# A change to a kernel

A Trainium2 kernel in Tile. Each change is traced through the code before it is run; then its result is given, and at the end why.

## The inputs

From the reference program:

~~~python
D_MODEL = 1024
BATCH = 1
SEQ = 512
DEPTH = 2
N_RET_HEADS = 4
RET_HEAD_DIM = 128
RET_WIDTH = N_RET_HEADS * RET_HEAD_DIM
POOL_WINDOWS = (2, 4, 8, 16)
POOL_GROUP_DIM = 128
POOL_WIDTH = len(POOL_WINDOWS) * POOL_GROUP_DIM
MIX_WIDTH = RET_WIDTH + POOL_WIDTH
IN_WIDTH = 4 * RET_WIDTH + POOL_WIDTH
CHUNK = 128
ROPE_BASE = 10000.0
CONV_WIDTH = 31
D_FF = -(-8 * D_MODEL // (3 * 256)) * 256
EPS = 1e-6
N_EVEN = (DEPTH + 1) // 2
N_ODD = DEPTH // 2
kernel_name = "retention_pool_conformer_hybrid"
_drawn_inputs = setup_inputs
def setup_inputs(seed: int = 0) -> dict:
    key = jax.random.key(seed)
    ks = jax.random.split(key, 24)
    f32 = jnp.float32
    def dense(k, shape, fan_in):
        return jax.random.normal(k, shape, f32) * (fan_in ** -0.5)
    def gain(k, shape):
        return 1.0 + 0.05 * jax.random.normal(k, shape, f32)
    def bias(k, shape):
        return 0.01 * jax.random.normal(k, shape, f32)
    return {
        "x": jax.random.normal(ks[0], (BATCH, SEQ, D_MODEL), f32),
        "positions": jnp.broadcast_to(jnp.arange(SEQ, dtype=jnp.int32), (BATCH, SEQ)),
        "mixer_norm_g": gain(ks[1], (DEPTH, D_MODEL)),
        "ffn_norm_g": gain(ks[2], (DEPTH, D_MODEL)),
        "final_norm_g": gain(ks[3], (D_MODEL,)),
        "ret_w_in": dense(ks[4], (N_EVEN, D_MODEL, IN_WIDTH), D_MODEL),
        "ret_norm_g": gain(ks[5], (N_EVEN, RET_WIDTH)),
        "pool_w": dense(ks[6], (N_EVEN, len(POOL_WINDOWS), POOL_GROUP_DIM, POOL_GROUP_DIM), POOL_GROUP_DIM),
        "pool_scale": gain(ks[7], (N_EVEN, POOL_WIDTH)),
        "mix_w_out": dense(ks[8], (N_EVEN, MIX_WIDTH, D_MODEL), MIX_WIDTH),
        "conv_w_pw1": dense(ks[9], (N_ODD, D_MODEL, 2 * D_MODEL), D_MODEL),
        "conv_b_pw1": bias(ks[10], (N_ODD, 2 * D_MODEL)),
        "conv_w_dw": dense(ks[11], (N_ODD, CONV_WIDTH, D_MODEL), CONV_WIDTH),
        "conv_b_dw": bias(ks[12], (N_ODD, D_MODEL)),
        "conv_ln_g": gain(ks[13], (N_ODD, D_MODEL)),
        "conv_ln_b": bias(ks[14], (N_ODD, D_MODEL)),
        "conv_w_pw2": dense(ks[15], (N_ODD, D_MODEL, D_MODEL), D_MODEL),
        "conv_b_pw2": bias(ks[16], (N_ODD, D_MODEL)),
        "ffn_w_gate": dense(ks[17], (DEPTH, D_MODEL, D_FF), D_MODEL),
        "ffn_w_up": dense(ks[18], (DEPTH, D_MODEL, D_FF), D_MODEL),
        "ffn_w_down": dense(ks[19], (DEPTH, D_FF, D_MODEL), D_FF),
    }
def setup_inputs(seed=0):
    import zlib
    import numpy as np
    out = dict(_drawn_inputs(seed))
    spreads = {}
    factors = {'ret_norm_g': 2.747,
     'conv_b_pw1': 8.0,
     'conv_b_dw': 6.593,
     'conv_ln_b': 22.095,
     'conv_b_pw2': 8.0,
     'pool_scale': 2.719,
     'conv_ln_g': 3.551}
    for name, (base, spread) in spreads.items():
        noise = np.random.default_rng([zlib.crc32(name.encode()), seed]).standard_normal(out[name].shape)
        drawn = base * np.exp(spread * noise) if base else spread * noise
        out[name] = __import__('jax').numpy.asarray(drawn.astype(out[name].dtype))
    for name, factor in factors.items():
        out[name] = (out[name] * factor).astype(out[name].dtype)
    return out
~~~

## The kernel

This version passes the check below. Parts that the changes do not touch are left out, as marked.

~~~python
import itertools
from contextlib import ExitStack
import numpy as np
import concourse.bass as bass
import concourse.tile as tile
from concourse import mybir
from concourse._compat import with_exitstack
F32 = mybir.dt.float32
F32R = mybir.dt.float32r
I32 = mybir.dt.int32
AF = mybir.ActivationFunctionType
ALU = mybir.AluOpType
PSUM = bass.MemoryType.PSUM
P = 128
D = 1024
S = 512
KT = D // P
NT = S // P
H = 4
DFF = 2816
FT = DFF // P
FH = FT // 2
NSTD = 4
GROUPS = [range(h + i, h + j) for h in (0, FH) for i, j in ((0, 3), (3, 7), (7, 11))]
CW = 31
EPS = 1e-6
CHUNK = 2048
AHEAD = 1
WARM = 10
FULL = slice(0, S)
NDVE = 3
HALVES = (slice(0, S // 2), slice(S // 2, S))
_VEC = {}
# ... lines 34 to 38 left out
NVEC = _at
_CON = {}
# ... lines 41 to 44 left out
NCON = _at
TWO_PI = 6.283185307179586476925286766559
S1 = 2048.0
MAGIC = 12582912.0
# ... lines 49 to 68 left out
def trunk(ctx: ExitStack, tc: tile.TileContext, a: dict):
    nc = tc.nc
    const = ctx.enter_context(tc.tile_pool(name="const", bufs=1))
    sm = ctx.enter_context(tc.tile_pool(name="sm", bufs=2))
    res = ctx.enter_context(tc.tile_pool(name="res", bufs=1))
    wp = ctx.enter_context(tc.tile_pool(name="wp", bufs=AHEAD + 1))
    xp = ctx.enter_context(tc.tile_pool(name="xp", bufs=1))
    wk = ctx.enter_context(tc.tile_pool(name="wk", bufs=2))
    pmm = ctx.enter_context(tc.tile_pool(name="pmm", bufs=3, space=PSUM))
    paux = ctx.enter_context(tc.tile_pool(name="paux", bufs=2, space=PSUM))
    vec = const.tile([P, NVEC], F32, name="vec")
    con = const.tile([P, NCON], F32, name="con")
    vg = const.tile([P, KT], F32, name="vg")
    def V(name, i=0, n=1):
        o, _ = _VEC[name]
        return vec[:, o + i:o + i + n]
    def C(name, i=0, n=None):
        o, w = _CON[name]
        return con[:, o + i:o + i + (w if n is None else n)]
    warm = sm.tile([P, 1], F32, tag="warm", name="warm", bufs=1)
# ... lines 89 to 93 left out
    zero = wk.tile([P, S], mybir.dt.bfloat16, tag="act", name="zero")
    nc.vector.memset(zero, 0.0)
    idle = paux.tile([P, S], F32, tag="aux", name="ps_idle")
# ... lines 97 to 111 left out
    CUT = [[slice(256 * i, 256 * j) for i, j in zip(at, at[1:])] for at in (range(KT + 1), (0, 1, 3, 5, KT))]
    def start_load():
# ... lines 114 to 118 left out
        if i != 1:
            raw = wp.tile([P, CHUNK], F32, tag="wr", name=f"wr{i}", bufs=AHEAD + 1)
        if i == 0:
            for k in range(KT):
# ... lines 123 to 125 left out
                if k == 0:
                    raws[1] = wp.tile([P, CHUNK], F32, tag="wr", name="wr1", bufs=AHEAD + 1)
# ... lines 128 to 140 left out
    BESIDE = (48, 16)
    def split_tiles(i, beside=False):
        t = wp.tile([P, P + 2 * CHUNK], F32R, tag=f"w{i % 2}", name=f"w{i}", bufs=1)
        at = [P + n * CHUNK - (BESIDE[n] if beside else 0) for n in range(2)]
        return [t[:, x:x + CHUNK] for x in at]
# ... lines 146 to 167 left out
    def first_chunks():
        loads = [split_load(), split_load()]
        for n in (0, 1):
            next(loads[n])
        for load in loads:
            for _ in load:
                pass
        state["used"] = 2
        return [ready.pop(("w_qk", j)) for j in range(2)]
    def chunk(name, j, ahead=AHEAD):
        i = state["used"]
        assert plan[i][:2] == (name, j), (plan[i], name, j)
        state["used"] += 1
        while state["next"] <= min(i + ahead, len(plan) - 1):
            for _ in split_load():
                pass
        return ready.pop((name, j))
    def mm3(out, wh, wl, xh, xl, start, stop):
        nc.tensor.matmul(out, lhsT=wh, rhs=xh, start=start, stop=False)
        nc.tensor.matmul(out, lhsT=wh, rhs=xl, start=False, stop=False)
        nc.tensor.matmul(out, lhsT=wl, rhs=xh, start=False, stop=stop)
    def feature_major(ps, wh, wl, xh, xl, cols=FULL, between={}, ks=range(KT)):
        for k in ks:
            if k in between:
                between[k]()
            for i in range(2):
                c = slice(i * P, (i + 1) * P)
                mm3(ps[:, i, cols], wh[:, k, c], wl[:, k, c], xh[k][:, cols], xl[k][:, cols], k == 0, k == KT - 1)
    def high_first(ps, wh, wl, xh, xl, cols, ks, k0=0):
        for low in range(2):
            for k in ks:
                for i in range(2):
                    c = slice(i * P, (i + 1) * P)
                    o = ps[:, i, cols]
                    if low:
                        nc.tensor.matmul(o, lhsT=wh[:, k - k0, c], rhs=xl[k][:, cols], start=False, stop=k == KT - 1)
                    else:
                        nc.tensor.matmul(o, lhsT=wh[:, k - k0, c], rhs=xh[k][:, cols], start=k == 0, stop=False)
                        nc.tensor.matmul(o, lhsT=wl[:, k - k0, c], rhs=xh[k][:, cols], start=False, stop=False)
    def split_scaled(h, l, src, scale):
        nc.scalar.activation(h, src, AF.Identity, scale=scale)
        nc.vector.scalar_tensor_tensor(l, src, scale, h.bitcast(F32), ALU.mult, ALU.subtract)
    def split(h, l, src):
        nc.scalar.copy(h, src)
        nc.vector.tensor_tensor(l, src, h.bitcast(F32), ALU.subtract)
    X = res.tile([P, KT, S], F32, name="X")
# ... lines 214 to 217 left out
    def norm_input(k, gain, acc, pool=None):
        pool = pool or xp
        xgh[k] = pool.tile([P, S], F32R, tag=f"xgh{k}", name=f"xgh{k}")
        xgl[k] = pool.tile([P, S], F32R, tag=f"xgl{k}", name=f"xgl{k}")
        split_scaled(xgh[k], xgl[k], X[:, k, :], gain)
        if acc is not None:
            square(k, acc)
    def square(k, acc):
        if k == 0:
            nc.scalar.activation(acc, X[:, 0, :], AF.Square)
        else:
            sq = wk.tile([P, S], F32, tag="sq", name=f"sq{k}")
            nc.scalar.activation(sq, X[:, k, :], AF.Square)
            nc.vector.tensor_tensor(acc, acc, sq, ALU.add)
    def rsqrt(hv, n, tag, pool=None):
        pool = pool or sm
        y = pool.tile([P, n], F32, tag=f"rs_y{tag}", name="rs_y")
        t = pool.tile([P, n], F32, tag=f"rs_t{tag}", name="rs_t")
        half = pool.tile([P, n], I32, tag=f"rs_i{tag}", name="rs_i")
        nc.vector.tensor_single_scalar(half, hv.bitcast(I32), 1, ALU.logical_shift_right)
        nc.vector.tensor_scalar(y.bitcast(I32), half, -1.0, float(0x5F3759DF - (1 << 22) - (1 << 31)), ALU.mult, ALU.add)
        for _ in range(3):
            nc.vector.tensor_tensor(t, y, y, ALU.mult)
            nc.vector.tensor_tensor(t, t, hv, ALU.mult)
            nc.vector.scalar_tensor_tensor(y, t, 1.5, y, ALU.subtract, ALU.mult)
        return y
    def token_sums(acc, cols=FULL):
        ps = paux.tile([P, S], F32, tag="aux", name="ps_ms")
        n = (cols.stop - cols.start) // P
        for t in range(n):
            at = cols.start + t * P
            nc.tensor.matmul(ps[:, t:t + 1], lhsT=acc[:, at:at + P], rhs=ones, start=True, stop=True)
        return ps[:, :n]
    def spread(v, name, out=None):
        n = v.shape[1]
        ps = paux.tile([P, S], F32, tag="aux", name=f"ps_{name}")
        for t in range(n):
            nc.tensor.matmul(ps[:, t * P:(t + 1) * P], lhsT=v[:, t:t + 1].to_broadcast([P, P]),
                             rhs=ident, start=True, stop=True)
        if out is None:
            out = wk.tile([P, n * P], F32, tag=f"bc_{name}", name=f"bc_{name}", bufs=1)
        nc.scalar.copy(out, ps[:, :n * P])
        return out
    def inv_rms(acc):
        v = sm.tile([P, NT], F32, tag="ms", name="ms")
        nc.vector.tensor_scalar(v, token_sums(acc), 0.5 / D, 0.5 * EPS, ALU.mult, ALU.add)
        return rsqrt(v, NT, "a4")
    def new_acc():
        return wk.tile([P, S], F32, tag="acc", name="acc", bufs=1)
    def pair(name):
        return pmm.tile([P, 2, S], F32, tag="mm", name=name)
# ... lines 269 to 283 left out
    def both(ap):
        return ap.unsqueeze(1).to_broadcast([P, 2, S])
    def mixer():
        nonlocal xin
        with ExitStack() as m:
            mx = m.enter_context(tc.tile_pool(name="mx", bufs=1, reuse_waits="tile"))
# ... lines 290 to 292 left out
            HP, HS = P // 2, S // 2
            posi = mx.tile([P, HS], I32, tag="u", name="posi")
# ... lines 295 to 297 left out
            qk = [xp.tile([P, S], F32, tag=f"xgh{i}", name=f"qk{i}") for i in range(8)]
# ... lines 299 to 311 left out
            ang = mx.tile([P, HS], F32, tag="win", name="ang", bufs=2)
            kq = mx.tile([P, HS], F32, tag="win", name="kq", bufs=2)
            cosr = mx.tile([P, S], F32, name="cosr")
            sinr = mx.tile([P, S], F32, name="sinr")
# ... lines 316 to 333 left out
            for j in range(4):
# ... lines 335 to 337 left out
                for i in range(2):
                    q = qk[2 * j + i]
                    b = wk.tile([P, S], F32, tag="act", name="rot")
# ... lines 341 to 345 left out
            dec = mx.tile([P, H, S], F32, name="dec")
            nc.sync.dma_start(dec, a["dec"].rearrange("h p s -> p h s"))
            pw = wk.tile([P, 4, P], F32, tag="gu", name="pw")
            pwh = mx.tile([P, 4, P], F32R, name="pwh")
            pwl = mx.tile([P, 4, P], F32R, name="pwl")
# ... lines 351 to 354 left out
            for g in range(4):
                mh[4 + g] = mx.tile([P, S], F32R, name=f"mh{4 + g}")
                ml[4 + g] = mx.tile([P, S], F32R, name=f"ml{4 + g}")
            def pool_group(gi, ps):
                w = (2, 4, 8, 16)[gi]
                u = mx.tile([P, P + S], F32, tag="u", name="u")[:, :16 + S]
# ... lines 361 to 363 left out
                while d < w:
                    nxt = mx.tile([P, P + S], F32, tag="win", name="win", bufs=2)[:, :16 + S]
# ... lines 366 to 368 left out
                y = wk.tile([P, S], F32, tag="act", name="y")
# ... lines 370 to 372 left out
                yh = mx.tile([P, S], F32R, tag="yh", name="yh")
                yl = mx.tile([P, S], F32R, tag="yl", name="yl")
                split(yh, yl, y)
                po = paux.tile([P, S], F32, tag="aux", name=f"ps_p{gi}")
# ... lines 377 to 402 left out
            def parts(h):
                qkp[h] = []
                for i, src in enumerate((qk[h], qk[4 + h])):
                    if h % 2 == 0:
                        h_, l_ = [xp.tile([P, S], F32R, tag=f"xgl{4 + 2 * i + n}", name=f"qk{n}_{h}") for n in range(2)]
                    elif i:
                        h_, l_ = [mx.tile([P, S], F32R, tag=t, name=f"k{t}{h}") for t in ("yh", "yl")]
                    else:
                        h_, l_ = [mx.tile([P, P + S], F32R, tag="win", name=f"q{n}_{h}", bufs=2)[:, :S] for n in range(2)]
                    split(h_, l_, src)
                    qkp[h] += [h_, l_]
            def scores(h):
                qh, ql, kh, kl = qkp.pop(h)
                sT = []
                for j in range(NT):
                    n = S - j * P
                    ps = paux.tile([P, S], F32, tag="aux", name=f"ps_s{h}{j}")
# ... lines 420 to 424 left out
                    s = mx.tile([P, n], F32, tag=f"sT{j}", name=f"sT{h}{j}", bufs=2)
# ... lines 426 to 431 left out
            v = [xp.tile([P, S], F32, tag=f"xgl{t}", name=f"v{t}") for t in range(NT)]
# ... lines 433 to 445 left out
            ret = [xp.tile([P, S], F32, tag=f"xgl{t}", name=f"ret{t}") for t in range(NT)]
            st = mx.tile([P, NT * H, 6], F32, name="st")
            ag = mx.tile([P, NT * H, 2], F32, name="ag")
# ... lines 449 to 457 left out
            var = mx.tile([P, NT * H], F32, name="var")
# ... lines 459 to 464 left out
            def gate(t, ps):
                sg = xp.tile([P, S], F32, tag=f"xgl{4 + t}", name=f"sg{t}")
                nc.scalar.activation(sg, ps, AF.Silu, scale=rtok[:, t:t + 1])
                nc.vector.tensor_tensor(ret[t], ret[t], sg, ALU.mult)
# ... lines 469 to 471 left out
            def turned(k):
                pt = paux.tile([P, S], F32, tag="aux", name=f"ps_t{k}")
                for t in range(NT):
                    nc.tensor.transpose(pt[:, t * P:(t + 1) * P], ret[t][:, k * P:(k + 1) * P], ident)
                mh[k] = mx.tile([P, S], F32R, tag=f"xgh{k}", name=f"mh{k}")
                ml[k] = mx.tile([P, S], F32R, tag=f"xgl{k}", name=f"ml{k}")
                split_scaled(mh[k], ml[k], pt, V("ret_g", k))
# ... lines 479 to 493 left out
    def ffn(layer, acc, gain):
        with tc.tile_pool(name=f"fx{layer}", bufs=1, reuse_waits="tile") as fx, \
                tc.tile_pool(name=f"fl{layer}", bufs=1, reuse_waits="tile") as fl, \
                tc.tile_pool(name=f"fh{layer}", bufs=1, reuse_waits="tile") as fh, \
                tc.tile_pool(name=f"fe{layer}", bufs=1, reuse_waits="tile") as fe, \
                tc.tile_pool(name=f"ff{layer}", bufs=1, reuse_waits="tile") as ff, \
                tc.manual_schedule(engines={mybir.EngineType.PE, mybir.EngineType.DVE, mybir.EngineType.Activation}):
            for pool, n in ((fe, P - BESIDE[0]), (ff, BESIDE[0] - BESIDE[1])):
                gap = pool.tile([P, n], F32, tag="gap", name=f"gap{layer}")
                nc.vector.memset(gap[:1, :1], 0.0)
            return ffn_in(layer, acc, gain, fx, fl, fh, fe, ff)
    def ffn_in(layer, acc, gain, fx, fl, fh, fe, ff):
        A, B = HALVES
        HS = S // 2
        Q = 4 * P
# ... lines 509 to 515 left out
        def load_gu(f):
            if NSTD <= f < FT:
                raw_g[f] = wp.tile([P, CHUNK], F32, tag="wr", name=f"wg{layer}_{f}", bufs=AHEAD + 1)
                nc.sync.dma_start(raw_g[f], a[f"w_gu{layer}"][f])
        def load_dn(s):
            if s >= len(steps):
                return
            n, j = steps[s]
            k = len(GROUPS[n]) * P
            half, at = GROUPS[n][0] // FH, GROUPS[n][0] % FH * P
            raw_d[s] = fx.tile([P, 2, 4 * P], F32, tag="dr", name=f"dr{layer}_{s}", bufs=2)
            for i in range(2):
                nc.sync.dma_start(raw_d[s][:, i, :k], a[f"w_dn{layer}"][8 * half + 2 * j + i][:, at:at + k])
        def block(t, half, r):
            return t.rearrange("p (h k r c) -> p h k r c", h=2, k=4, r=2)[:, half, :, r, :]
        def plain_parts(f):
            raw = raw_g[f].rearrange("p (k r c) -> p k r c", k=8, r=2)
            for at, k in ((slice(0, 8), slice(0, 2 * Q)), (slice(4, 8), slice(2 * Q, 3 * Q))):
                yield raw[:, at, 0 if k.start == 0 else 1, :], k
        def three(ap):
            return ap.rearrange("p (k c) -> p k c", c=P)
        def plain_hi(f):
            if f >= FT:
                return
            if f % 2 == NSTD % 2:
                t = [q.tile([P, 3 * Q], F32R, tag=g, name=f"{g}{layer}_{f}") for q, g in ((fe, "eh"), (ff, "el"))]
            else:
                t = [x[:, :3 * Q] for x in split_tiles(base + NSTD - 1, True)]
            plain[f] = t
            for raw, c in plain_parts(f):
                nc.scalar.copy(three(t[0][:, c]), raw)
        def plain_lo(f):
            if f < FT:
                h, l = plain[f]
                for raw, c in plain_parts(f):
                    nc.vector.tensor_tensor(three(l[:, c]), raw, three(h[:, c].bitcast(F32)), ALU.subtract)
        def add_up(f):
            if f < FT:
                a11, a21, a12, a22 = [block(raw_g[f], half, r) for half in range(2) for r in range(2)]
                for o, i in ((a22, a21), (a21, a11), (a11, a22), (a12, a11)):
                    nc.vector.tensor_tensor(o, o, i, ALU.add)
        SUMS = {1: (1, 1), 2: (0, 0), 3: (0, 1), 4: (1, 0)}
        def sums_hi(f, i):
            if f >= FT:
                return
            if f not in sums:
                sums[f] = split_tiles(base + NSTD, True)
            nc.scalar.copy(block(sums[f][0], *SUMS[i]), block(raw_g[f], *SUMS[i]))
        def sums_lo(f):
            if f < FT:
                h, l = sums[f]
                nc.vector.tensor_tensor(l, raw_g[f], h.bitcast(F32), ALU.subtract)
        def dn_tiles(s):
            if s in dn or s >= len(steps):
                return
            late = s >= FT - first and (s - FT + first) % 2 == 0
            if layer and s >= len(steps) - 2:
                dn[s] = split_tiles(base + s, True)
            elif late:
                dn[s] = [q.tile([P, 3 * Q], F32R, tag=g, name=f"{g}{layer}d{s}")[:, i:i + 2 * Q]
                         for q, g, i in zip((fe, ff), ("eh", "el"), BESIDE)]
            else:
                dn[s] = [fx.tile([P, 2 * Q], F32R, tag=g, name=f"{g}{layer}d{s}") for g in ("dh", "dl")]
        def dn_part(t, s):
            return t[:, :4 * 2 * P].rearrange("p (i c) -> p i c", i=2)[:, :, :len(GROUPS[steps[s][0]]) * P]
        def dn_hi(s, i):
            if s < len(steps):
                dn_tiles(s)
                nc.scalar.copy(dn_part(dn[s][0], s)[:, i, :], dn_part(raw_d[s].rearrange("p i c -> p (i c)"), s)[:, i, :])
        def dn_lo(s):
            if s < len(steps):
                h, l = [dn_part(x, s) for x in dn[s]]
                nc.vector.tensor_tensor(l, dn_part(raw_d[s].rearrange("p i c -> p (i c)"), s), h.bitcast(F32),
                                        ALU.subtract)
        def weights(s):
            for i in range(2):
                dn_hi(s, i)
            dn_lo(s)
            load_dn(s + 2)
        th, tl, t4 = [None] * 4, [None] * 4, []
        xg, xr = {}, {}
        def scaled(k):
            xg[k] = wk.tile([P, 4, HS], F32, tag="gu", name=f"xg{k}")
            for i in range(2):
                nc.scalar.activation(xg[k][:, 2 * i:2 * i + 2, :], X[:, k + 4 * i, :].rearrange("p (h t) -> p h t", h=2),
                                     AF.Identity, scale=V("ffn_g", 8 * layer + k + 4 * i))
        def combined(k):
            g, r = xg[k], fx.tile([P, 3, HS], F32, tag="xr", name=f"xr{k}")
# ... lines 604 to 607 left out
            if k % 2 == 0:
                t4.append(fx.tile([P, 2, HS], F32, tag="hl", name=f"t4_{k}", bufs=8))
            nc.vector.scalar_tensor_tensor(t4[k // 2][:, k % 2, :], r[:, 1, :], -1.0, b21, ALU.mult, ALU.subtract)
            th[k] = fh.tile([P, 3 * HS], F32R, tag=f"th{k}", name=f"th{layer}_{k}")
            tl[k] = fl.tile([P, 3 * HS], F32R, tag=f"tl{k}", name=f"tl{layer}_{k}")
            xr[k] = r.rearrange("p b t -> p (b t)")
            nc.scalar.copy(th[k], xr[k])
        def combined_lo(k):
            nc.vector.tensor_tensor(tl[k], xr[k], th[k].bitcast(F32), ALU.subtract)
        def last_operand():
            for k in range(4):
                split(xgh[k][:, B], xgl[k][:, B], t4[k // 2][:, k % 2, :])
        def product(out, w, xs, first):
            h, l = w
            for k in range(4):
                xh, xl = xs(k)
                for n, (u, v) in enumerate(((h, xh), (h, xl), (l, xh))):
                    nc.tensor.matmul(out, lhsT=u[:, k, :], rhs=v, start=first and k == 0 and n == 0,
                                     stop=k == 3 and n == 2, skip_group_check=True)
        def plain_of(f, i):
            return [three(x)[:, 4 * i:4 * i + 4, :] for x in plain[f]]
        def sum_of(f, i):
            return [block(x, *SUMS[i]) for x in sums[f]]
        def whole(k0, cols):
            return lambda k: (xgh[k0 + k][:, cols], xgl[k0 + k][:, cols])
        def part(i):
            s = slice(i * HS, (i + 1) * HS)
            return lambda k: (th[k][:, s], tl[k][:, s])
        def store_hidden(f, s, t, sign=None):
            if sign is None:
                nc.vector.tensor_tensor(s, s, t, ALU.mult)
            else:
                nc.vector.scalar_tensor_tensor(s, s, sign, t, ALU.mult, ALU.mult)
            hh[f] = fx.tile([P, S], F32R, tag="hh", name=f"hh{f}", bufs=8)
            hl[f] = fx.tile([P, S], F32R, tag="hl", name=f"hl{f}", bufs=8)
            nc.scalar.copy(hh[f], s)
            return lambda: nc.vector.tensor_tensor(hl[f], s, hh[f].bitcast(F32), ALU.subtract)
        def hidden(f, ps):
            t = wk.tile([P, 2, S], F32, tag="gu", name="gu")
            s = wk.tile([P, S], F32, tag="act", name="act")
            nc.vector.tensor_tensor(t, ps, both(row["rb"]), ALU.mult)
            nc.scalar.activation(s, t[:, 0, :], AF.Silu)
            yield
            rest = store_hidden(f, s, t[:, 1, :], -1.0)
            yield
            rest()
            yield
        def down(ps, s, i, ks, cols=FULL, out=None):
            n, j = steps[s]
            g = GROUPS[n]
            wh, wl = [dn_part(x, s)[:, i, :].rearrange("p (k c) -> p k c", c=P) for x in dn[s]]
            for k in ks:
                mm3(ps[:, i, cols] if out is None else out, wh[:, k, :], wl[:, k, :], hh[g[k]][:, cols],
                    hl[g[k]][:, cols], k == 0, k == len(g) - 1)
        def piece(s):
            ps = pair(f"ps_dn{s}")
            for i in range(2):
                down(ps, s, i, range(len(GROUPS[steps[s][0]])))
            return ps
        def add_piece(s, ps, *args):
            add_residual(steps[s][1], ps, *args, sign=ALU.subtract)
        def cycle(f, before):
            s = f - first
            x, y = [pair(f"ps_{n}{f}")[:, 0, :HS] for n in "xy"]
            z = paux.tile([P, S], F32, tag="aux", name=f"ps_z{f}")[:, :HS]
            sn = [wk.tile([P, 2, HS], F32, tag="sq", name=f"sn{i}") for i in range(2)]
            g = wk.tile([P, 2, S], F32, tag="gu", name="gu")
            sil = wk.tile([P, S], F32, tag="act", name="act")
# ... lines 676 to 773 left out
        before = lambda: add_piece(0, p0)
# ... lines 775 to 780 left out
        before = lambda: add_piece(s0 - 1, ps)
# ... lines 782 to 797 left out
    def finish(s0, before, steps, acc, weights, piece, add_piece, down):
        A, B = HALVES
        HS = S // 2
        pts, stats = {}, {}
        def squared(k, cols):
            sq = wk.tile([P, cols.stop - cols.start], F32, tag="sq", name="sqf")
            nc.scalar.activation(sq, X[:, k, cols], AF.Square)
            return sq
        def add_squares(sq, cols):
            nc.vector.tensor_tensor(acc[:, cols], acc[:, cols], sq, ALU.add)
        def gains(ks, cols):
            for k in ks:
                nc.scalar.activation(X[:, k, cols], X[:, k, cols], AF.Identity, scale=V("fin_g", k))
        def half_piece(ps, s, i, cols):
            down(ps, s, i, range(4), cols, ps[:, i, :])
        def bank(ps):
            return ps.rearrange("p (i t) -> p i t", i=2)
        def tail_add(ps, s, cols, tiles=(0, 1)):
            j = 2 * steps[s][1]
            x = X[:, j + tiles[0]:j + tiles[-1] + 1, cols]
            nc.vector.tensor_tensor(x, x, ps[:, tiles[0]:tiles[-1] + 1, :], ALU.subtract)
        def turn(t, ks):
            if t not in pts:
                pts[t] = pair(f"ps_x{t}")
            for k in ks:
                nc.tensor.transpose(pts[t][:, k // 4, k % 4 * P:(k % 4 + 1) * P], X[:, k, t * P:(t + 1) * P], ident)
        def sums(cols, parts, first=True, last=True):
            if first:
                stats[cols.start] = paux.tile([P, S], F32, tag="aux", name="ps_fs")
            for t in range(2):
                for n, src in enumerate(parts):
                    nc.tensor.matmul(stats[cols.start][:, t:t + 1], lhsT=src[:, t * P:(t + 1) * P], rhs=ones,
                                     start=first and n == 0 and t == 0, stop=last and n == len(parts) - 1, skip_group_check=True)
        def row_rsqrt(cols):
            v = sm.tile([P, 2], F32, tag="ms2", name="ms")
            nc.vector.tensor_scalar(v, stats[cols.start][:, :2], 0.5 / D, 0.5 * EPS, ALU.mult, ALU.add)
            return rsqrt(v, 2, "a2")
        def scale_row(t, i, r, vector):
            o = wk.tile([P, S], F32, tag=("act", "gu")[vector], name="o")
            src, r = pts[t][:, i, :], r[:, t % 2:t % 2 + 1]
            if vector:
                nc.vector.tensor_scalar_mul(o, src, r)
            else:
                nc.scalar.mul(o, src, r)
            nc.sync.dma_start(a["out"][t * P:(t + 1) * P, i * S:(i + 1) * S], o)
# ... lines 843 to 849 left out
        nc.scalar.activation(acc, X[:, 0, :], AF.Square)
        add_squares(squared(1, FULL), FULL)
        pa = bank(pair("ps_ta")[:, 0, :])
        half_piece(pa, s0 + 2, 0, A)
        half_piece(pa, s0 + 2, 1, A)
        add_piece(s0 + 1, pss[1])
        add_squares(squared(2, FULL), FULL)
        sq = squared(3, FULL)
        tail_add(pa, s0 + 2, A)
        add_squares(sq, FULL)
        for k in (4, 5):
            add_squares(squared(k, A), A)
        gains((0, 1), FULL)
        pc = bank(paux.tile([P, S], F32, tag="aux", name="ps_tc"))
        half_piece(pc, s0 + 3, 0, A)
# ... lines 865 to 869 left out
        half_piece(pb, s0 + 2, 1, B)
        gains((2, 3), FULL)
        gains((4, 5, 6, 7), A)
        sums(A, [acc[:, A]] + sqa)
# ... lines 874 to 877 left out
        pd = [bank(paux.tile([P, S], F32, tag="aux", name=f"ps_td{i}")) for i in range(2)]
# ... lines 879 to 905 left out
    def conv(acc):
        with ExitStack() as m:
            cx = m.enter_context(tc.tile_pool(name="cx", bufs=1, reuse_waits="tile"))
            cw = m.enter_context(tc.tile_pool(name="cw", bufs=2, reuse_waits="tile"))
            W = CW + S
            HS = S // 2
            d = cx.tile([P, KT, S], F32, name="d")
            zf = [cx.tile([P, 4 * S], F32, tag=f"zl{i}", name=f"zf{i}") for i in range(2)]
            zls = [None] * KT
            zh = cx.tile([P, KT, S], F32R, name="zh")
            dsum = new_acc()
            mus = cx.tile([P, S], F32, name="mus")
            lrs = cx.tile([P, S], F32, name="lrs")
            us, Rs, dgs = {}, {}, {}
            def gated(j, ps, cols, between=lambda: None):
                n = cols.stop - cols.start
                if j not in us:
                    us[j] = zf[0][:, :W] if j == 2 else cw.tile([P, W], F32, tag="uv" if j < 2 else "u", name=f"u{j}")
                    nc.vector.memset(us[j][:, :CW], 0.0)
                t = wk.tile([P, 2, n], F32, tag="gu", name="gu")
                s = wk.tile([P, n], F32, tag="act", name="act")
                nc.vector.tensor_tensor(t, ps[:, :, cols], rb[:, cols].unsqueeze(1).to_broadcast([P, 2, n]), ALU.mult)
                nc.scalar.activation(s, t[:, 1, :], AF.Sigmoid, bias=V("b_pw1", 8 + j))
                between()
                nc.vector.scalar_tensor_tensor(us[j][:, CW + cols.start:CW + cols.stop], t[:, 0, :], V("b_pw1", j), s,
                                               ALU.add, ALU.mult)
            def to_rows(j, cols):
                if j not in Rs:
                    Rs[j] = (cw.tile([P, 4, 28 + S], F32, tag="R", name=f"R{j}") if j != 5 else
                             zh.rearrange("p k t -> p (k t)")[:, :4 * (28 + S)].bitcast(F32)
                             .rearrange("p (i t) -> p i t", i=4))
                lo, hi = cols.start + 28 if cols.start else 0, cols.stop + 28
                for q in range(4):
                    nc.sync.dma_start(Rs[j][32 * q:32 * q + 32, :, lo:hi],
                                      us[j][:, q + lo:q + hi])
            def diagonals(j):
                if j < 5:
                    dgs[j] = cw.tile([P, 4, 8, 32], F32, tag="dg", name=f"dg{j}")
                else:
                    t, at = {5: (0, 1024), 6: (1, 0), 7: (1, 1024)}[j]
                    dgs[j] = zf[t][:, at:at + 1024].rearrange("p (i g c) -> p i g c", i=4, g=8)
                nc.gpsimd.tensor_tensor(
                    dgs[j].rearrange("p i g c -> p (i g) c"),
                    V("dw", 32 * j, 32).unsqueeze(2).to_broadcast([P, 32, 32]),
                    C("mask32").unsqueeze(1).to_broadcast([P, 32, 32]), ALU.mult)
            def conv_tile(j, cols, between={}, ps=None):
                ps = ps if ps is not None else paux.tile([P, S], F32, tag="aux", name=f"ps_c{j}")
                n = cols.stop - cols.start
                for g in range(8):
                    if g in between:
                        between[g]()
                    for i in range(4):
                        nc.tensor.matmul(ps[32 * i:32 * i + 32, :n], lhsT=dgs[j][:, i, g, :],
                                         rhs=Rs[j][:, i, 4 * g + cols.start:4 * g + cols.stop],
                                         start=g == 0, stop=g == 7, skip_group_check=True)
                return ps[:, :n]
            PV = (0, NDVE)
            s1 = dsum
            s2 = cx.tile([P, S], F32, name="s2")
            piv = mus
            def bias_tile(j, ps):
                nc.scalar.activation(d[:, j, :], ps, AF.Identity, bias=V("b_dw", j))
            def second_sums(j, cols):
                sq = s2 if j == PV[0] else wk.tile([P, cols.stop - cols.start], F32, tag="sq", name="sqc")
                nc.scalar.activation(sq, d[:, j, cols], AF.Square)
                def add():
                    if j != PV[0]:
                        nc.vector.tensor_tensor(s2[:, cols], s2[:, cols], sq, ALU.add)
                return add
            def pivot_tile(j, ps, cols, later=False):
                dj = d[:, j, cols]
                nc.vector.scalar_tensor_tensor(dj, ps, V("b_dw", j), piv[:, cols], ALU.add, ALU.subtract)
                nc.vector.tensor_tensor(s1[:, cols], s1[:, cols], dj, ALU.add)
                rest = second_sums(j, cols)
                return rest if later else rest()
            def two(ap):
                return ap.unsqueeze(1).to_broadcast([P, 2, HS])
            def stats(cols):
                p1, p2 = token_sums(s1, cols), token_sums(s2, cols)
                mean = sm.tile([P, 2], F32, tag="lm", name="mean", bufs=1)
                var = sm.tile([P, 2], F32, tag="lv", name="var", bufs=1)
                t = sm.tile([P, 2], F32, tag="lt", name="msq", bufs=1)
                nc.vector.tensor_scalar_mul(mean, p1, 1.0 / D)
                nc.vector.tensor_scalar(var, p2, 0.5 / D, 0.5 * EPS, ALU.mult, ALU.add)
                nc.vector.scalar_tensor_tensor(t, mean, 0.5, mean, ALU.mult, ALU.mult)
                nc.vector.tensor_tensor(var, var, t, ALU.subtract)
                return mean, rsqrt(var, 2, "a2")
            def centre(j, cols):
                dj = d[:, j:j + 2, cols]
                nc.vector.tensor_tensor(dj, dj, two(mus[:, cols]), ALU.subtract)
            def swish(j, cols):
                dj = d[:, j:j + 2, cols]
                nc.vector.tensor_tensor(dj, dj, two(lrs[:, cols]), ALU.mult)
                for i in (j, j + 1):
                    nc.scalar.activation(d[:, i, cols], d[:, i, cols], AF.Silu, scale=V("ln_g", i), bias=V("ln_b", i))
            def z_hi(j, cols):
                nc.scalar.copy(zh[:, j:j + 2, cols], d[:, j:j + 2, cols])
            def z_lo(j, cols):
                if zls[j] is None:
                    t = cx.tile([P, 4, S], F32R, tag=f"zl{j // 4}", name=f"zl{j // 4}")
                    zls[j:j + 4] = [t[:, k, :] for k in range(4)]
                    zl[j // 4] = t
                nc.vector.tensor_tensor(zl[j // 4][:, j % 4:j % 4 + 2, cols], d[:, j:j + 2, cols], zh[:, j:j + 2, cols].bitcast(F32),
                                        ALU.subtract)
            row = {}
            def pivot_sum():
                nc.vector.tensor_tensor(dsum, d[:, PV[0], :], d[:, PV[1], :], ALU.add)
                row["sum"] = token_sums(dsum)
            def pivot_mean():
                row["piv"] = sm.tile([P, NT], F32, tag="lp", name="piv", bufs=1)
                nc.vector.tensor_scalar_mul(row["piv"], row["sum"], 1.0 / (2 * P))
            def into_sums(j, between=lambda: None):
                dj = d[:, j, :]
                nc.vector.tensor_tensor(dj, dj, piv, ALU.subtract)
                if j not in PV:
                    nc.vector.tensor_tensor(s1, s1, dj, ALU.add)
                rest = second_sums(j, FULL)
                between()
                rest()
            taps = iter([(j, q) for j in range(NDVE) for q in range(CW)])
            def some_taps(n):
                for j, q in itertools.islice(taps, n):
                    o, src = d[:, j, :], us[j][:, 1 + q:1 + q + S]
                    if q == 0:
                        nc.vector.tensor_scalar(o, src, V("dwc", CW * j), V("b_dw", j), ALU.mult, ALU.add)
                    else:
                        nc.vector.scalar_tensor_tensor(o, src, V("dwc", CW * j + q), o, ALU.mult, ALU.add)
            A, B = HALVES
            zhs = [zh[:, k, :] for k in range(KT)]
            zl = {}
            def note(name, f, *args):
                row[name] = f(*args)
            def split_next(pieces=1):
                for _ in split_load(pieces):
                    pass
            def split_rest():
                i = state["next"]
                state["next"] += 1
                name, j, kt, c = plan[i]
                raw = raws.pop(i)
                wh, wl = split_tiles(i, (name, j) in halved)
                ready[(name, j)] = [x.rearrange("p (k c) -> p k c", c=c) for x in (wh, wl)]
                for at in (slice(0, CHUNK // 2), slice(CHUNK // 2, CHUNK)):
                    nc.scalar.copy(wh[:, at], raw[:, at])
                    nc.scalar.mul(wl[:, at], wh[:, at].bitcast(F32), -1.0)
                    nc.gpsimd.dma_start(wl[:, at], raw[:, at], accum_op=ALU.add)
            def one_tap():
                some_taps(1)
            def proj(j, between={}):
                pss[j] = pair(f"ps_pw{j}")
                feature_major(pss[j], *chunk("w_pw1", j, 0), xgh, xgl, between=between)
            def out_proj(w, j, cols):
                for i, q in enumerate((q0, q1)):
                    c = slice(2 * P * i, 2 * P * (i + 1))
                    high_first(q, w[0][:, :, c], w[1][:, :, c], zhs, zls, cols, range(j, j + 2), j // 4 * 4)
            pss = {}
            for j in range(NDVE, KT):
                diagonals(j)
            with tc.manual_schedule(engines={mybir.EngineType.PE, mybir.EngineType.DVE, mybir.EngineType.Activation,
                                             mybir.EngineType.SP}):
                start_load()
                split_next()
                start_load()
                start_load()
                proj(0, {7: lambda: note("r", inv_rms, acc)})
                split_rest()
                proj(1, {2: lambda: note("rb", spread, row["r"], "rms")})
                rb = row["rb"]
                start_load()
                gated(0, pss[0], FULL)
                some_taps(9)
                split_rest()
                proj(2)
                some_taps(1)
                gated(1, pss[1], FULL, one_tap)
                start_load()
                some_taps(11)
                split_rest()
                proj(3)
                some_taps(1)
                gated(2, pss[2], FULL, one_tap)
                start_load()
                some_taps(11)
                split_rest()
                proj(4)
                some_taps(1)
                gated(3, pss[3], FULL, one_tap)
                to_rows(3, FULL)
                start_load()
                some_taps(11)
                split_rest()
                proj(5)
                some_taps(1)
                gated(4, pss[4], FULL, one_tap)
                to_rows(4, FULL)
                start_load()
                some_taps(11)
                split_rest()
                c3 = conv_tile(3, FULL)
                some_taps(1)
                gated(5, pss[5], FULL, one_tap)
                start_load()
                to_rows(5, FULL)
                bias_tile(3, c3)
                some_taps(8)
                proj(6, {4: lambda: (pivot_sum(), some_taps(1), pivot_mean(), some_taps(7)),
                         7: lambda: spread(row["piv"], "mu", piv)})
                split_rest()
                nc.vector.scalar_tensor_tensor(s1, piv, -2.0, dsum, ALU.mult, ALU.add)
                c4 = conv_tile(4, FULL)
                for i in PV:
                    into_sums(i, lambda: some_taps(2))
                gated(6, pss[6], FULL, one_tap)
                to_rows(6, FULL)
                start_load()
                proj(7)
                into_sums(1)
                some_taps(NDVE * CW)
                into_sums(2)
                pivot_tile(4, c4, FULL)
                c5 = conv_tile(5, FULL)
                gated(7, pss[7], FULL)
                for cols in HALVES:
                    to_rows(7, cols)
                nc.scalar.activation(warm, warm, AF.Silu)
                split_next()
                p6, p7 = [pair(f"ps_c{j}") for j in (6, 7)]
                c6 = conv_tile(6, A, ps=p6[:, 0, :])
                pivot_tile(5, c5, FULL)
                c7 = conv_tile(7, A, ps=p7[:, 0, :])
                pivot_tile(6, c6, A)
                pivot_tile(7, c7, A)
                c6 = conv_tile(6, B, ps=p6[:, 1, :], between={3: lambda: note("A", stats, A), 7: lambda: spread(row["A"][0], "mu", mus[:, A])})
                centre(0, A)
                c7 = conv_tile(7, B, ps=p7[:, 1, :], between={2: lambda: spread(row["A"][1], "lrs", lrs[:, A])})
                swish(0, A)
                z_hi(0, A)
                centre(2, A)
                rest = pivot_tile(6, c6, B, True)
                swish(2, A)
                z_hi(2, A)
                z_lo(0, A)
                rest()
                centre(4, A)
                swish(4, A)
                z_hi(4, A)
                z_lo(2, A)
                rest = pivot_tile(7, c7, B, True)
                centre(6, A)
                rest()
                swish(6, A)
                z_hi(6, A)
                w0 = chunk("w_pw2", 0, 0)
                w1 = chunk("w_pw2", 1, 0)
                q0, q1 = [pair(f"ps_p2{j}") for j in range(2)]
                out_proj(w0, 0, A)
                out_proj(w0, 2, A)
                z_lo(4, A)
                note("B", stats, B)
                out_proj(w1, 4, A)
                spread(row["B"][0], "mu", mus[:, B])
                spread(row["B"][1], "lrs", lrs[:, B])
                z_lo(6, A)
                out_proj(w1, 6, A)
                centre(0, B)
                swish(0, B)
                z_hi(0, B)
                centre(2, B)
                swish(2, B)
                z_hi(2, B)
                centre(4, B)
                z_lo(0, B)
                swish(4, B)
                z_hi(4, B)
                centre(6, B)
                z_lo(2, B)
                swish(6, B)
                z_hi(6, B)
                z_lo(4, B)
                z_lo(6, B)
                for w, j in ((w0, 0), (w0, 2), (w1, 4), (w1, 6)):
                    out_proj(w, j, B)
                split_next(4)
            nacc = new_acc()
            for j in range(4):
                ps = (q0, q1)[j] if j < 2 else pair(f"ps_p2{j}")
                if j >= 2:
                    feature_major(ps, *chunk("w_pw2", j, 0 if j == 2 else AHEAD), zhs, zls)
                add_residual(j, ps, lambda k: V("ffn_g", 8 + k), nacc, bias=lambda k: V("b_pw2", k))
            return nacc
    acc = mixer()
    acc = ffn(0, acc, lambda k: V("mix_g", 8 + k))
    acc = conv(acc)
    acc = ffn(1, acc, None)
def _chunks(w, cols, kt=None):
    K, M = w.shape
    kt = K // P if kt is None else kt
    n = K // (kt * P)
    a = w.reshape(n, kt, P, M // cols, cols).transpose(0, 3, 2, 1, 4)
    return np.ascontiguousarray(a).reshape(n * (M // cols), P, kt * cols)
def _paired(a, b):
    K, M = a.shape
    return np.stack([a.reshape(K, M // P, P), b.reshape(K, M // P, P)], 2).reshape(K, 2 * M)
def _cols(v):
    return np.asarray(v).reshape(-1, P).T
def _constants():
    f = np.float32
    con = np.zeros((P, NCON), f)
    idx = np.arange(P)
    o = _CON["ident"][0]
    con[idx, o + idx] = 1.0
    con[idx, _CON["mask32"][0] + idx % 32] = 1.0
    half = P // 2
    inv = f(10000.0) ** (-np.arange(half, dtype=f) / f(half))
    con[:, _CON["invf"][0]] = np.tile(inv.astype(f), 2)
    con[:, _CON["ones"][0]] = 1.0
    for g, w in enumerate((2, 4, 8, 16)):
        o = _CON["invc"][0] + 16 * g
        con[:, o:o + 16] = (f(1.0) / np.minimum(np.arange(16) + 1, w).astype(f))[None]
    lg = np.log1p(-(2.0 ** (-5.0 - np.arange(H, dtype=f)))).astype(np.float64)
    rel = np.arange(S)[None, :] - idx[:, None]
    dec = np.where(rel >= 0, np.exp(lg[:, None, None] * np.maximum(rel, 0)), 0.0) * P ** -0.5
    return con, dec.astype(f)
def kernel(**inputs):
    import concourse.bacc as _bacc
    from concourse.bass_utils import run_bass_kernel_spmd as _run
    g = {k: np.asarray(v) for k, v in inputs.items()}
    w_in = g["ret_w_in"][0]
    con, dec = _constants()
    dw = np.zeros((32, D), np.float32)
    dw[1:] = g["conv_w_dw"][0]
    dw = dw.reshape(8, 4, KT, 4, 32).transpose(1, 4, 2, 3, 0).reshape(P, 256)
    order = np.arange(D).reshape(KT, P)
    order[NDVE:] = order[NDVE:].reshape(-1, 4, 32).transpose(0, 2, 1).reshape(-1, P)
    order = np.concatenate([order.reshape(-1), D + order.reshape(-1)])
    pw1 = g["conv_w_pw1"][0][:, order]
    vec = np.concatenate(
        [_cols(g["mixer_norm_g"]), _cols(g["ffn_norm_g"]), _cols(g["final_norm_g"]), _cols(g["ret_norm_g"]),
         _cols(g["pool_scale"]), _cols(g["conv_b_pw1"][0][order]), _cols(g["conv_b_dw"]), _cols(g["conv_ln_g"]),
         _cols(g["conv_ln_b"]), _cols(g["conv_b_pw2"]), dw,
         *(g["conv_w_dw"][0][:, j * P:(j + 1) * P].T for j in range(NDVE))], axis=1)
    ins = {
        "xT": g["x"][0].T, "pos": g["positions"][0], "vec": vec, "con": con, "dec": dec,
        "w_qk": _chunks(w_in[:, :1024], 256), "w_v": _chunks(w_in[:, 1024:1536], 512, 4),
        "w_g": _chunks(w_in[:, 1536:2048], 512, 4), "w_u": _chunks(w_in[:, 2048:], 256),
        "pool_w": g["pool_w"][0], "w_o": _chunks(g["mix_w_out"][0], 256),
        "w_pw1": _chunks(_paired(pw1[:, :D], pw1[:, D:]), 256), "w_pw2": _chunks(g["conv_w_pw2"][0], 256),
    }
    for i in range(2):
        ins[f"w_gu{i}"] = _chunks(_paired(g["ffn_w_gate"][i], g["ffn_w_up"][i]), 256)
        ins[f"w_dn{i}"] = _chunks(g["ffn_w_down"][i], P, FH)
    nc = _bacc.Bacc("TRN2", target_bir_lowering=False, num_devices=1)
    arrays, args = {}, {}
    for name, v in ins.items():
        v = np.ascontiguousarray(v)
        arrays[f"in_{name}"] = v
        args[name] = nc.dram_tensor(f"in_{name}", v.shape, mybir.dt.from_np(v.dtype), kind="ExternalInput").ap()
    args["out"] = nc.dram_tensor("out_0", (S, D), F32, kind="ExternalOutput").ap()
    with tile.TileContext(nc) as tc:
        trunk(tc, args)
    r = _run(nc, [arrays], core_ids=[0])
    return r.results[0]["out_0"].reshape(1, S, D)
~~~

## The check

Each version is built for the chip and then run in the instruction-level simulator with its race detector on. The run must end, and the outputs must be finite and agree with the reference within bounds. A version can fail by a data race, a semaphore race, a deadlock, NaN or inf, wrong values, a read of memory that it has not written, or a refusal by the build. The simulator fills memory that was never written with NaN and refuses most reads of bytes that still belong to an earlier tile. Tile gives a tile its slot at its first write; tiles of one tag take their slots in the order in which the code first writes them, while other ready work may be reordered; a deadlock over slots is found when the kernel is built.

## Change 1, to the kernel above

~~~diff
--- before.py
+++ after.py
@@ -1121,20 +1121,21 @@
                 proj(7)
                 into_sums(1)
                 some_taps(NDVE * CW)
-                into_sums(2)
-                pivot_tile(4, c4, FULL)
                 c5 = conv_tile(5, FULL)
                 gated(7, pss[7], FULL)
                 for cols in HALVES:
                     to_rows(7, cols)
                 nc.scalar.activation(warm, warm, AF.Silu)
-                split_next()
+                split_rest()
+                into_sums(2)
+                pivot_tile(4, c4, FULL)
                 p6, p7 = [pair(f"ps_c{j}") for j in (6, 7)]
                 c6 = conv_tile(6, A, ps=p6[:, 0, :])
                 pivot_tile(5, c5, FULL)
                 c7 = conv_tile(7, A, ps=p7[:, 0, :])
                 pivot_tile(6, c6, A)
                 pivot_tile(7, c7, A)
+                split_rest()
                 c6 = conv_tile(6, B, ps=p6[:, 1, :], between={3: lambda: note("A", stats, A), 7: lambda: spread(row["A"][0], "mu", mus[:, A])})
                 centre(0, A)
                 c7 = conv_tile(7, B, ps=p7[:, 1, :], between={2: lambda: spread(row["A"][1], "lrs", lrs[:, A])})
~~~

### Trace

1. Hunk by hunk.
- `into_sums(2)` and `pivot_tile(4, c4, FULL)` move behind `conv_tile(5)`, `gated(7)` and `to_rows(7)`. They touch `d`, `s1`, `s2`, `piv`, the tag `sq` and the `aux` bank of c4.
- `split_next()` becomes `split_rest()`. It touches `wr`, one `w{i % 2}` slot, `ready` and `state["next"]`.
- A second `split_rest()` is added after `pivot_tile(7, c7, A)`, on the other `w` slot.

2. Which plan entries are split? Call w_pw1 0 entry b. The first `split_next` takes b and the seven existing `split_rest` calls take b+1 to b+7, one before each of proj(1) to proj(7). The changed call takes b+8 (w_pw2 0) and the added one takes b+9 (w_pw2 1). `chunk("w_pw2", 1, 0)` runs `while state["next"] <= min(i + ahead, ...)` with i = b+9 and next = b+10, so it no longer splits and pops `ready`. Both names are present.

3. Is `raws.pop(i)` served? `split_rest` starts no load. Ten printed `start_load()` calls stand before proj(7). Counting from b, they reach b+9 even if `split_load` adds none: the tenth stands before `proj(7)`. The bodies of `start_load` and `split_load` are left out. `first_chunks` and `chunk` call only `split_load`, so it must be able to start missing loads, and b+10 is reached through `split_next(4)`.

4. Slots of `wr`, two of them. b+8 takes b+6's slot and b+9 takes b+7's. Both earlier raws are last read by the accumulating DMAs of `split_rest`, traced before the new writes. Nothing waits on a later instruction.

5. Slots of `w0`/`w1`, one each. b+8 shares parity with b+6, last read in proj(6). b+9 shares parity with b+7, last read in proj(7). Both new splits come after proj(7) in the code, so the ACT copies wait only on earlier PE work. b+10 takes b+8's slot in `split_next(4)`, after the last `out_proj(w0, ..., B)`. No cycle appears.

6. Is the accumulate ordered? The order is `nc.scalar.copy(wh...)`, `nc.scalar.mul(wl..., -1.0)`, then `nc.gpsimd.dma_start(wl[:, at], raw[:, at], accum_op=ALU.add)`. The Trainium skill's DMA page makes accumulation SWDGE only, which the gpsimd queue is, and warns about another access to the same bytes in between. Here the two halves are disjoint, and Tile tracks the mul before the DMA and the DMA before the matmul that reads `wl`. The result is raw − wh, the same low part as a subtraction.

7. Does the layout hold for w_pw2? `out_proj` reads `w[0][:, :, c]` with c up to 512 and k − k0 in 0..3, so entries b+8 and b+9 need kt = 4, c = 512, which is 2048 columns. `split_rest` rearranges with `c=c` from the plan, giving four by 512. Whether `raw` already lies in that order depends on the hidden `start_load`. `split_rest` also handles `halved` with the shifted tile. The printed lines show no permutation needed.

8. PSUM with c4 held longer. The `aux` order is c3, ps_ms, ps_mu, c4, c5 over two slots. c5 needs the slot of ps_mu, freed by the `spread` copy into `piv`. The next aux tile is in `stats`, after both pivot tiles. The `mm` pairs p6 and p7 take the slots of pss[5] and pss[6], whose `gated` calls have been traced. The banks suffice.

9. Moved sums. `some_taps(NDVE * CW)` finishes `d[:, 2, :]` before `into_sums(2)`. `gated(7)` touches none of `d`, `s1`, `s2`. The order of additions into s1 and s2 stays 1, 2, 4, 5, 6, 7. All are complete for A before `stats(A)` at g = 3 of c6 B. Each `sq` tile is consumed by its own `add` before two more follow.

10. Rows. R7 needs R4's slot, so `conv_tile(4)` must be over; it precedes on PE. `gated(7)` needs pss[7] and `rb`. ACT then does the warm Silu, the b+8 copies and the squares; DVE waits on those squares, whose own inputs are earlier DVE writes.

11. Weighing: slots, banks, order and names all close. The riskiest access is the accumulate into w_pw2's `wl`, closed by the traced `scalar.mul` before it and by the reshape with the plan's own c. What remains open is the hidden raw layout and load bookkeeping. The forecast is a pass.

Verdict before the run: it passes the check (chance of passing: 82 in 100).

### Result

The version deadlocked.

~~~text
DeadlockException: Deadlock detected!
Tile w28_5872 (needed by I-5873, InstTensorCopy from kernel.py::1049) is waiting for a slot of tag 'w0' of pool 'wp' (bufs=1); all of that tag's slots are held by w26_5595.
Tile wr30_6376 (needed by I-6377, InstDMACopy from kernel.py::139) is waiting for a slot of tag 'wr' of pool 'wp' (bufs=2); all of that tag's slots are held by wr28_5659, wr29_6267.
If the tiles on a line above must be live at the same time, raise bufs= for their tag or give some of them another tag.
  line 1265, in kernel: with tile.TileContext(nc) as tc:
~~~

## Trying a fix

`w28` waits at line 1049, the copy in `split_rest`; `w26` holds the only `w0` slot. The tile ids, counted through the printed calls, put `w26_5595` at the call before `proj(7)` and `w28_5872` at the added call. Likely `w_pw1` 0 was split before `conv`, so each call splits one chunk later than step 2 says: 26 and 27 are `w_pw2` 0 and 1, and 28 is `w_pw2` 2. `w26` is then read until the last `out_proj(w0, j, B)`, behind the blocked copy on the ordered ACT queue. `wr30` only follows: `wr28` and `wr29` await their splits. The repair here is to leave 28 to `split_next(4)`. Dropping the added call does so; a second `w0` slot would cost space and cure only an unneeded early split.

~~~diff
--- before.py
+++ after.py
@@ -1136,5 +1136,4 @@
                 pivot_tile(6, c6, A)
                 pivot_tile(7, c7, A)
-                split_rest()
                 c6 = conv_tile(6, B, ps=p6[:, 1, :], between={3: lambda: note("A", stats, A), 7: lambda: spread(row["A"][0], "mu", mus[:, A])})
                 centre(0, A)
~~~

Chunk 27 takes the `w1` slot after `proj(7)`, the last reader of 25. Chunk 28 is again split after the last `out_proj(w0, ..., B)`, so the cycle is gone. Both halves of the output weights still pass through `split_rest`, and 26 already did so in the passing kernel, which supports the layout. The remaining risks are the load count in left-out lines and the moved sums, whose slots and order close on paper. A pass is expected. Chance of passing: 91 in 100.

The patched version passed the check.

The run confirms that the build orders every instruction and that the moved sums pass together with the changed call. It was not run on a chip. The patch cures the fault and gives up only the added early split. The forecast's "Both halves of the output weights" is false: `split_rest` takes `w_pw2` 0 and 1, while 2 and 3 go through `split_load`. What was split before `conv` is a guess at left-out lines, borne out by the counted ids.

## Why change 1 failed

The rule that decides is that a slot stays held until the last reader of its tile. The code's `bufs=1` gives the tag `w0` one slot, and the deadlock report shows `w26` holding it. The last readers here, the `out_proj` matmuls on `w0`, need `zh`, which `z_hi` writes on the Activation engine, and `manual_schedule` keeps every `z_hi` behind the blocked copy. Before the change, `split_next(4)` stood after every `out_proj`, so the same slot was asked for only when its readers had been ordered.

On a chip. The build stops while the instructions are being ordered, so no program exists and nothing reaches a chip.

The trace in hindsight. Step 2 went wrong: "The first `split_next` takes b". It assumed that nothing was split ahead on entry. By `_chunks`, 14 entries stand before the FFN, and `NSTD = 4` adds four of `w_gu0`, so b is 18 and the opening call takes 19. Step 3's "Counting from b" fails the same way: the report's `wr28` is the tenth load, so the loads reach b+10.

Step 5 compared the added split with the wrong reader and closed it with `proj(7)`. It also said that b+10 comes "after the last `out_proj(w0, ..., B)`", so one shifted index would have exposed the cycle.

Step 7's "The printed lines show no permutation needed" is false: `_chunks(g["conv_w_pw2"][0], 256)` packs each chunk as eight by 256, so the left-out load must rearrange them. That did not cause the failure. Nor did step 9's order for s2, which leaves out `into_sums(3)`: it adds its squares to s2 before those of 1.

With the index on entry known, printed code could have shown the fault. Counted from 19, the old calls already supply both `w0` and `w1`, so an extra call must reach `w_pw2` 2.

To carry over. When a change adds a split to a look-ahead weight stream, fix the stream's index on entry, including chunks already split ahead, and name the last reader of the chunk in the slot the new split takes. Under a manual schedule, check that this reader needs nothing, directly or through other instructions, that is queued behind the split on an engine the split uses.
